# A change to a kernel

A Trainium2 kernel in Tile. Each change is traced through the code before it is run; then its result is given, and at the end why.

## The inputs

From the reference program:

~~~python
D_MODEL = 1024
BATCH = 1
SEQ = 256
DEPTH = 2
GRID_W = 64
N_GROUPS = 4
GROUP_W = D_MODEL // N_GROUPS
NA_HEADS = 4
NA_HEAD_DIM = GROUP_W // NA_HEADS
WIN_H = 8
WIN_W = 16
RWKV_HEADS = 4
RWKV_HEAD_DIM = GROUP_W // RWKV_HEADS
DECAY_LORA = 32
AAA_LORA = 32
GATE_LORA = 64
LN_X_EPS = 64e-5
POOL_GROUPS = 4
POOL_CH = GROUP_W // POOL_GROUPS
POOL_WINDOWS = (2, 4, 8, 16)
CONV_K = 3
FFN_DIM = 7 * D_MODEL // 2
N_EXPERTS = 8
TOP_K = 2
EXPERT_FFN = 7 * D_MODEL // 2
MOE_BLOCK = 256
N_DENSE = (DEPTH + 1) // 2
N_MOE = DEPTH // 2
RMS_EPS = 1e-6
RW_SHIFT_W = 3 * GROUP_W + DECAY_LORA + AAA_LORA
IN_W = 3 * GROUP_W + RW_SHIFT_W + GATE_LORA + GROUP_W + 3 * GROUP_W
kernel_name = 'hybrid_parallel_groups_encoder'
_drawn_inputs = setup_inputs
def setup_inputs(seed: int = 0) -> dict:
    key = jax.random.key(seed)
    keys = iter(jax.random.split(key, 32))
    def nrm(shape, std):
        return std * jax.random.normal(next(keys), shape, jnp.float32)
    def unif(shape, lo, hi):
        return jax.random.uniform(next(keys), shape, jnp.float32, lo, hi)
    G, L = GROUP_W, DEPTH
    return {
        'x': nrm((BATCH, SEQ, D_MODEL), 1.0),
        'c': nrm((BATCH, D_MODEL), 1.0),
        'ada_w': nrm((L, D_MODEL, 6 * D_MODEL), 0.5 * D_MODEL ** -0.5),
        'ada_b': nrm((L, 6 * D_MODEL), 0.02),
        'norm_g': 1.0 + nrm((L, 4, D_MODEL), 0.05),
        'w_in': nrm((L, D_MODEL, IN_W), D_MODEL ** -0.5),
        'w_out': nrm((L, N_GROUPS * G, D_MODEL), (N_GROUPS * G) ** -0.5),
        'na_rpb': nrm((L, NA_HEADS, 2 * WIN_H - 1, 2 * WIN_W - 1), 0.05),
        'rw_mu': unif((L, 2, RW_SHIFT_W), 0.0, 1.0),
        'rw_w0': unif((L, 2, G), -6.0, -1.0),
        'rw_w2': nrm((L, 2, DECAY_LORA, G), 0.5 * DECAY_LORA ** -0.5),
        'rw_a0': nrm((L, 2, G), 0.1),
        'rw_a2': nrm((L, 2, AAA_LORA, G), 0.5 * AAA_LORA ** -0.5),
        'rw_k_k': 0.85 + nrm((L, G), 0.05),
        'rw_k_a': 1.0 + nrm((L, G), 0.05),
        'rw_r_k': nrm((L, RWKV_HEADS, RWKV_HEAD_DIM), 0.1),
        'rw_lnx_w': 1.0 + nrm((L, G), 0.05),
        'rw_lnx_b': nrm((L, G), 0.02),
        'rw_g2': nrm((L, GATE_LORA, G), GATE_LORA ** -0.5),
        'pool_w': nrm((L, POOL_GROUPS, POOL_CH, POOL_CH), POOL_CH ** -0.5),
        'pool_scale': 1.0 + nrm((L, G), 0.1),
        'conv_w': nrm((L, CONV_K, G), CONV_K ** -0.5),
        'ffn_w1': nrm((N_DENSE, D_MODEL, FFN_DIM), D_MODEL ** -0.5),
        'ffn_w3': nrm((N_DENSE, D_MODEL, FFN_DIM), D_MODEL ** -0.5),
        'ffn_w2': nrm((N_DENSE, FFN_DIM, D_MODEL), FFN_DIM ** -0.5),
        'router_w': nrm((N_MOE, D_MODEL, N_EXPERTS), D_MODEL ** -0.5),
        'moe_w1': nrm((N_MOE, N_EXPERTS, D_MODEL, EXPERT_FFN), D_MODEL ** -0.5),
        'moe_w3': nrm((N_MOE, N_EXPERTS, D_MODEL, EXPERT_FFN), D_MODEL ** -0.5),
        'moe_w2': nrm((N_MOE, N_EXPERTS, EXPERT_FFN, D_MODEL), EXPERT_FFN ** -0.5),
    }
def setup_inputs(seed=0):
    import zlib
    import numpy as np
    out = dict(_drawn_inputs(seed))
    spreads = {}
    factors = {'na_rpb': 5.584, 'rw_w2': 4.566, 'rw_a0': 2.911, 'rw_lnx_w': 3.311, 'rw_lnx_b': 8.0}
    for name, (base, spread) in spreads.items():
        noise = np.random.default_rng([zlib.crc32(name.encode()), seed]).standard_normal(out[name].shape)
        drawn = base * np.exp(spread * noise) if base else spread * noise
        out[name] = __import__('jax').numpy.asarray(drawn.astype(out[name].dtype))
    for name, factor in factors.items():
        out[name] = (out[name] * factor).astype(out[name].dtype)
    return out
~~~

## The kernel

This version passes the check below. Parts that the changes do not touch are left out, as marked.

~~~python
from contextlib import ExitStack
import numpy as np
import concourse.bass as bass
import concourse.tile as tile
from concourse import mybir
from concourse._compat import with_exitstack
F32 = mybir.dt.float32
F32R = mybir.dt.float32r
U8 = mybir.dt.uint8
I32 = mybir.dt.int32
BF = mybir.dt.bfloat16
U32 = mybir.dt.uint32
AF = mybir.ActivationFunctionType
OP = mybir.AluOpType
AX = mybir.AxisListType
PSUM = bass.MemoryType.PSUM
T = 256
D = 1024
KB = D // 128
RMS_EPS = 1e-6
LN_X_EPS = 64e-5
DECAY = -0.6065306597126334
NE = 8
FFN_IT = 14
CAP = 96
NG = CAP // 32
SUP = (256, 256, 256, 128)
NCH = 42
NOV = 5
WINDOWS = (2, 4, 8, 16)
SH_M, SC_M, GT_M, SH_F, SC_F, GT_F = range(6)
_PC = [("mu", 14), ("w0", 4), ("a0", 4), ("kk", 2), ("ka", 2), ("rk", 2), ("lnw", 2), ("lnb", 2),
       ("ps", 2), ("cw", 6), ("ng", 32), ("ab", 48)]
PCO = {}
_o = 0
for _n, _w in _PC:
    PCO[_n] = _o
    _o += _w
NPC = _o
_CST = [("ident", 128), ("i2", 64), ("bones", 128), ("bones64", 128), ("m1s", 256), ("m1i", 128), ("m3", 256),
        ("iota", 128), ("it8", 8), ("tris", 128),
        ("ones", 128)]
CSO = {}
_o = 0
for _n, _w in _CST:
    CSO[_n] = (_o, _w)
    _o += _w
NCST = _o
NLV = 5
NSLOT = 47
MRAW = 6
FV = (2, 4, 3)
ORDER = (('00zzzzqqqaqaq0a00a0a0a00000pp00a000a00000pa00f000a00af00000a0000rcarf00rfrffccrcfffffo11gf'
# ... lines 54 to 56 left out
SWITCH = (0, 0)
FSTART = 1
HK = 3
HOLD = (1, 4)
HADA = 16
LATE = (3,)
XNA = (0,)
APARTS = (1, 1, 2, 2)
XPOS = 1
# ... lines 66 to 101 left out
        sb, tb = s[:, None] // b, t2[None] // b
# ... lines 103 to 109 left out
def kernel_body(ctx, tc, x, cc, cst, cst2, msk, ada, pcol, lora, poolw, rpb, win, winl, wout,
                               ffn, router, moe, out, stop=None):
    nc = tc.nc
    pe, act, dve, pool = nc.tensor, nc.scalar, nc.vector, nc.gpsimd
    per = ctx.enter_context(tc.tile_pool(name="per", bufs=1))
    wp = ctx.enter_context(tc.tile_pool(name="wp", bufs=2))
    psum = ctx.enter_context(tc.tile_pool(name="psum", bufs=4, space=PSUM))
    def pa(name="pa"):
        return psum.tile([128, 512], F32, name=name, tag="A", bufs=4)
    def pb(name="pb"):
        return psum.tile([128, 512], F32, name=name, tag="B", bufs=4)
    cs = per.tile([128, NCST], F32, name="cs")
    mk = per.tile([128, (NLV + 1) * 256], U8, name="mk")
    xr = per.tile([128, 2, D], F32, name="xr")
    row2 = per.tile([128, 2 * D], F32, name="row2")
    cB, gtB = row2[:, 0:D], row2[:, D:2 * D]
    pcs = [per.tile([128, NPC], F32, name=f"pcs{l}") for l in range(2)]
    mods = [per.tile([128, 6, KB], F32, name=f"mods{l}") for l in range(2)]
    gcol = [per.tile([128, 4, KB], F32, name=f"gcol{l}") for l in range(2)]
    epsc = per.tile([128, 3], F32, name="epsc")
    rt = per.tile([128, KB * NE + 128], F32, name="rt")
    identr = per.tile([128, 128], F32R, name="identr")
    trisb = per.tile([128, 128], BF, name="trisb")
    onesb = per.tile([128, 128], BF, name="onesb")
# ... lines 134 to 138 left out
    def C(n):
        o, w = CSO[n]
        return cs[:, o:o + w]
    ident = C("ident")
    def P(l, n, i=0, w=1):
        return pcs[l][:, PCO[n] + i:PCO[n] + i + w]
    def mm(o, a, b, start=True, stop=True):
        pe.matmul(o, a, b, start=start, stop=stop)
    def mm3(o, ah, al, bh, bl, start, stop):
        pe.matmul(o, ah, bh, start=start, stop=False)
        pe.matmul(o, ah, bl, start=False, stop=False)
        pe.matmul(o, al, bh, start=False, stop=stop)
    NOSYNC = mybir.DependencyInfo(mybir.DependencyClass.NoSync, mybir.DependencyReason.DATA)
    hold = {"free": 0, "n": 0, "ada": 0, "act": None, "dve": None}
    def hold_from(free, n, a, d):
        hold.update(free=free, n=n, ada=HADA, act=a, dve=d)
    def held(a_ops, d_ops):
        if hold["free"] > 0:
            hold["free"] -= 1
        elif hold["n"] > 0:
            hold["n"] -= 1
            for ops, by in ((a_ops, hold["act"]), (d_ops, hold["dve"])):
                for i in ops if by is not None else ():
                    tc.add_manual_dep(i.ins, by.ins.name, NOSYNC, reason="behind the nearer work")
    NR, NH = 3, 2
    xw = {"pool": None, "r": 0, "h": 0, "nr": 0, "nh": 0, "front": iter(())}
    def slot(kind, base, extra, tag, dt, name, width):
        if xw["pool"] is not None and xw[kind] % (base + extra) >= base:
            return xw["pool"].tile([128, width], dt, name=name, tag="x" + tag, bufs=extra)
        return wp.tile([128, width], dt, name=name, tag=tag, bufs=base)
    def raw_chunk(src, w=2048, parts=1):
        raw = next(xw["front"], None)
        if raw is None:
            xw["r"] += 1
            raw = slot("r", NR, xw["nr"], "raw", F32, "raw", 2048)
        for q in range(parts):
            c = slice(q * w // parts, (q + 1) * w // parts)
            nc.sync.dma_start(raw[:, c], src[:, c])
        return raw
    def chunk(src, w=2048, parts=1):
        raw = raw_chunk(src, w, parts)
        ops, his, los = ([], []), [], []
        for q in range(w // 1024):
            c = slice(q * 1024, (q + 1) * 1024)
            xw["h"] += 1
            hi = slot("h", 2 * NH, 2 * xw["nh"], "hi", F32R, "whi", 1024)
            lo = slot("h", 2 * NH, 2 * xw["nh"], "lo", F32R, "wlo", 1024)
            ops[0].append(act.activation(hi, raw[:, c], AF.Copy))
            ops[1].append(dve.tensor_sub(lo, raw[:, c], hi.bitcast(F32)))
            his.append(hi)
            los.append(lo)
        held(*ops)
        def pieces(ts):
            def piece(j, n):
                h = j * 2 // n
                j -= h * n // 2
                return ts[h][:, j * 2048 // n:(j + 1) * 2048 // n]
            return piece
        return pieces(his), pieces(los)
    def extra(st, nr, nh):
        xw.update(pool=st.enter_context(tc.tile_pool(name="xw", bufs=1, reuse_waits="tile")), r=0, h=0, nr=nr, nh=nh)
        st.callback(lambda: xw.update(pool=None))
    def split(hi, lo, src):
        act.activation(hi, src, AF.Copy)
        dve.tensor_sub(lo, src, hi.bitcast(F32))
    def bcast_col(dst, col, mk_=None):
        for hf in range(2):
            p = (mk_ or pb)("bc")
            for j in range(4):
                mm(p[:, j * 128:(j + 1) * 128],
                   col[:, 4 * hf + j:4 * hf + j + 1].to_broadcast([128, 128]), ident)
            act.activation(dst[:, hf * 512:(hf + 1) * 512], p, AF.Copy)
    def ada_chunk(l, v, ch, parts=1):
        raw = raw_chunk(ada[l, v, ch], parts=parts)
        js = slice(2 * ch, 2 * ch + 2)
        for j in range(2):
            k = 2 * ch + j
# ... lines 216 to 218 left out
            if hold["ada"] > 0:
                hold["ada"] -= 1
                tc.add_manual_dep(r.ins, hold["dve"].ins.name, NOSYNC, reason="behind the nearer work")
# ... lines 222 to 228 left out
    def ada_vec(l, v):
        for ch in range(4):
            ada_chunk(l, v, ch)
    pin = {"last": None, "pl": None}
    def use_lnexp():
        pl = act.preload_act_table_set("natural_log_exp_and_others")
        if pin["last"] is not None:
            tc.add_manual_dep(pl.ins, pin["last"].ins.name, NOSYNC, reason="table set after its last user")
        pin["pl"] = pl
    def after_pl(i):
        if pin["pl"] is not None:
            tc.add_manual_dep(i.ins, pin["pl"].ins.name, NOSYNC, reason="table set before its first user")
            pin["pl"] = None
        return i
    def other_set(i):
        pin["last"] = i
    def rsqrt_of(dst, src, scale, eps):
        after_pl(act.activation(dst, src, AF.Ln, scale=scale, bias=eps))
        act.activation(dst, dst, AF.Exp, scale=-0.5)
    def rstd_of(parts):
        rs = per.tile([128, 2], F32, name="rs", tag="rs", bufs=2)
        ss = per.tile([128, 2, 2], F32, name="ss", tag="ss", bufs=2)
        for tb in range(2):
            for i, ap in enumerate(parts[tb]):
                j = per.tile([128, 512], BF, name="junk", tag="junk", bufs=2)
                act.activation(j, ap, AF.Square, accum_out=ss[:, tb, i:i + 1])
            r = rs[:, tb:tb + 1]
            dve.tensor_add(r, ss[:, tb, 0:1], ss[:, tb, 1:2])
            rsqrt_of(r, r, 1.0 / D, epsc[:, 0:1])
        return rs
    HALF = [slice(0, 512), slice(512, 1024)]
    def x_halves():
        return [[xr[:, tb, h] for h in HALF] for tb in range(2)]
    def h_transposed(l, w, v_sh, al):
        HH, HL = [], []
        rs = rstd_of(x_halves())
        xn = [[None, None] for _ in range(2)]
        for tb in range(2):
# ... lines 267 to 272 left out
        for k2 in range(KB // 2):
# ... lines 274 to 287 left out
            if k2 == HK:
                hold_from(*HOLD, a, d)
            HH.append(hh)
            HL.append(hl)
        return HH, HL
    def v4(ap):
        return ap.rearrange("p (n f) -> p n f", n=4)
    def residual(ys, dst=None):
        rs = rstd_of(ys)
        for tb in range(2):
            for i, y in enumerate(ys[tb]):
                dve.tensor_mul(y, y, gtB[:, HALF[i]])
            for i, y in enumerate(ys[tb]):
                xh = xr[:, tb, HALF[i]]
                dve.scalar_tensor_tensor(xh, y, rs[:, tb:tb + 1], xh, op0=OP.mult, op1=OP.add)
                if dst is not None:
                    (nc.sync, act)[i].dma_start(dst[:, tb, HALF[i]], xh)
    def mixer(l, fillers):
        with ExitStack() as st:
            mp = st.enter_context(tc.tile_pool(name=f"mix{l}", bufs=1, reuse_waits="tile"))
            def slot_(name, dt=F32):
                return mp.tile([128, 512], dt, name=name, tag="s", bufs=NSLOT)
            def et(name, dt=F32):
                return slot_(name, dt).rearrange("p (e t) -> p e t", e=2)
            def n8(name):
                return slot_(name).rearrange("p (n f) -> p n f", n=8)
            def bd4(name):
                b = slot_(name).rearrange("p (n h t) -> p n h t", n=4, h=2)
                pool.memset(b[0:64, :, 1, :], 0.0)
                pool.memset(b[64:128, :, 0, :], 0.0)
                return b
            def flat(b, n):
                return b[:, n].rearrange("p h t -> p (h t)")
            HS = [slice(0, 64), slice(64, 128)]
            def put_bd(b, src):
                for h in range(2):
                    act.activation(b[HS[h], :, h, :], src[HS[h]], AF.Copy)
            lr = mp.tile([128, 5, T], F32, name="lr")
            pw = mp.tile([128, 2, 128], F32, name="pw")
            c2 = mp.tile([128, 2, 512], F32, name="c2")
            zr = mp.tile([128, 7, T + 2], F32, name="zr")
            omu = mp.tile([128, 14], F32, name="omu")
            hw0 = mp.tile([128, 4], F32, name="hw0")
            ha0 = mp.tile([128, 4], F32, name="ha0")
            oka = mp.tile([128, 2], F32, name="oka")
# ... lines 333 to 341 left out
            def z_pair(ci, mk_, nb=2):
                if nb == 1:
                    hi, lo = chunk(winl[l], 1024)
                else:
                    hi, lo = chunk(win[l, ci])
                p = mk_("z").rearrange("p (b t) -> p b t", b=2)
                for b in range(nb):
                    for k in range(KB):
                        mm3(p[:, b, :], hi(b * KB + k, 16), lo(b * KB + k, 16), hh[k // 2][:, k % 2, :],
                            hl[k // 2][:, k % 2, :], k == 0, k == KB - 1)
                return p
            def shifted(b, e):
                return zr[:, b, 0:T] if e == 0 else zr[:, b, 2:T + 2]
            def cur(b):
                return zr[:, b, 1:T + 1]
            p = z_pair(0, pb, nb=1)
            act.activation(zr[:, 6, 1:T + 1], p[:, 0, :], AF.Copy)
            lin = mp.tile([128, 2, T], F32, name="lin")
# ... lines 360 to 366 left out
            def z_rwkv(i):
                p = z_pair(i, pb)
                act.activation(zr[:, 2 * i:2 * i + 2, 1:T + 1], p, AF.Copy)
            st_r = {}
            def zmix(b, name):
                z = et(name)
                for e in range(2):
                    act.activation(z[:, e, :], cur(b), AF.Identity, scale=omu[:, e * 7 + b:e * 7 + b + 1])
                    dve.scalar_tensor_tensor(z[:, e, :], shifted(b, e), P(l, "mu", e * 7 + b), z[:, e, :],
                                             op0=OP.mult, op1=OP.add)
                return z
# ... lines 378 to 393 left out
            def rw_prep(hp):
# ... lines 395 to 419 left out
                dve.scalar_tensor_tensor(kn, zk, P(l, "kk", hp), iv, op0=OP.mult, op1=OP.mult)
# ... lines 421 to 425 left out
                def c4(ap):
                    return ap.rearrange("p e (c t) -> p e c t", c=4)
# ... lines 428 to 437 left out
                B = {n: [] for n in "ABKV"}
# ... lines 439 to 450 left out
            def b4(ap):
                return ap.to_broadcast([128, 4] + list(ap.shape[2:]))
            bk = {}
            def rw_core(hp):
                R = st_r[hp]
# ... lines 456 to 518 left out
                for i in range(4):
                    for e in range(2):
# ... lines 521 to 525 left out
                        t_ = mp.tile([128, 128], F32, name="tU", tag="tU", bufs=2)
# ... lines 527 to 529 left out
                        if i < 3:
                            tc_ = c * 64 + (63 if e == 0 else 0)
                            dec = R["eP"][:, e, tc_:tc_ + 1]
                            if i:
                                sd = mp.tile([128, 128], F32, name="sd", tag="sd", bufs=2)
# ... lines 535 to 581 left out
            late = []
            def out_proj(ci, y, first, last, half=None):
                bs = (0, 1) if half is None else (half,)
                yh, yl = et("yhi", F32R), et("ylo", F32R)
# ... lines 586 to 595 left out
                def block(tb):
                    ts = slice(tb * 128, (tb + 1) * 128)
                    for hf in range(2):
                        for j, b in enumerate(bs):
                            i = 2 * j + hf
                            mm3(ya[tb, hf], yh[:, b, ts], yl[:, b, ts], hi(i, 4), lo(i, 4),
                                first and j == 0, last and b == 1)
# ... lines 603 to 613 left out
            Y = {}
            def attention():
# ... lines 616 to 640 left out
                for qb in range(2):
                    qs = slice(qb * 128, (qb + 1) * 128)
                    sm = mp.tile([128, 2, 4], F32, name="sm", tag="sm", bufs=2)
# ... lines 644 to 681 left out
            def wide(name):
                return mp.tile([128, 2, T + 32], F32, name=name, tag="wide", bufs=3)
            def pooling():
                PD = 16
# ... lines 686 to 714 left out
            def conv():
# ... lines 716 to 731 left out
                for b in range(2):
                    act.activation(y[:, b, :], pr[:, b, 0:T], AF.Identity, scale=P(l, "cw", b))
                    for k in (1, 2):
                        dve.scalar_tensor_tensor(y[:, b, :], pr[:, b, k:k + T], P(l, "cw", 2 * k + b), y[:, b, :],
                                                 op0=OP.mult, op1=OP.add)
                dve.tensor_mul(y, y, b_)
                yield
            yrw = et("yrw")
            def fill(n):
                for _ in range(n):
                    if fillers:
                        fillers.pop(0)()
                        yield
            def outs():
                yield from out_proj(0, Y["a"], True, False)
                yield from out_proj(1, Y["c"], False, False)
                yield from out_proj(2, Y["d"], False, False)
                yield from out_proj(3, yrw, False, False, 0)
            def front():
# ... lines 751 to 764 left out
                if l == 0:
                    mraw = raw_chunk(msk, (NLV + 1) * 256)
                    act.activation(mk, mraw[:, :(NLV + 1) * 256], AF.Copy)
                    nc.sync.dma_start(pcs[1], pcol[1])
                    pool.memset(rt[:, KB * NE:], 0.0)
                    nc.sync.dma_start(rt[:, 0:KB * NE], router)
                    act.activation(identr, ident, AF.Copy)
                    act.activation(trisb, C("tris"), AF.Copy)
                    act.activation(onesb, C("ones"), AF.Copy)
                yield
            def gate_row():
                if l == 0:
                    bcast_col(gtB, gcol[l][:, 1, :])
                yield
# ... lines 779 to 783 left out
            def step(k):
                n = parts[k]
                if n is None:
                    return
                if not seen[k]:
                    for j in needs.get(k, ""):
# ... lines 790 to 792 left out
                        else:
                            while parts[j] is not None:
                                step(j)
                seen[k] += 1
                if k == "1" and seen[k] > SWITCH[l] or k == "o":
                    bk[1] = pb
                if next(n, StopIteration) is StopIteration:
                    parts[k] = None
            for k in ORDER[l] + "zq0apcfgr1o":
                step(k)
            for k in "zq0apcfgr1o":
                while parts[k] is not None:
                    step(k)
            for _ in out_proj(3, yrw, False, True, 1):
                pass
            residual([[ya[tb, 0], ya[tb, 1]] for tb in range(2)])
    def ffn_layer(l, fillers):
        with ExitStack() as st:
            extra(st, 4, 2)
            fp = st.enter_context(tc.tile_pool(name="ffn", bufs=2, reuse_waits="tile"))
            hal = lambda n, dt=F32: fp.tile([128, 2, T], dt, name=n, tag=n, bufs=2 if n == "hf" else 4)
# ... lines 814 to 816 left out
            def up(it):
                g = []
                for w in range(2):
                    hi, lo = chunk(ffn[it, w])
                    p = pb(f"g{w}").rearrange("p (b t) -> p b t", b=2)
                    for b in range(2):
                        for k in range(KB):
                            mm3(p[:, b, :], hi(b * KB + k, 16), lo(b * KB + k, 16), hh[k // 2][:, k % 2, :],
                                hl[k // 2][:, k % 2, :], k == 0, k == KB - 1)
                    g.append(p)
                sg = fp.tile([128, 2, T], F32, name="sg")
                other_set(act.activation(sg, g[0], AF.Silu))
                dve.tensor_mul(sg, sg, g[1])
                ah = fp.tile([128, 2, T], F32R, name="ah")
                al = fp.tile([128, 2, T], F32R, name="al")
                split(ah, al, sg)
                return ah, al
            def down(it, ah, al):
                hi, lo = chunk(ffn[it, 2])
                for tb in range(2):
                    ts = slice(tb * 128, (tb + 1) * 128)
                    for hf in range(2):
                        for b in range(2):
                            mm3(ya[tb][hf], ah[:, b, ts], al[:, b, ts], hi(2 * b + hf, 4), lo(2 * b + hf, 4),
                                it == 0 and b == 0, it == FFN_IT - 1 and b == 1)
            prev = None
            done = 0
            for it in range(FFN_IT):
                a = up(it)
                if prev is not None:
                    down(it - 1, *prev)
                prev = a
                while done < nf and done * (FFN_IT - FSTART) < (it + 1 - FSTART) * nf:
                    fillers[done]()
                    done += 1
# ... lines 852 to 856 left out
    def moe_router(l):
        rtg = per.tile([128, KB * NE + 128], F32, name="rtg")
        pool.memset(rtg[:, KB * NE:], 0.0)
        dve.tensor_mul(rtg[:, 0:KB * NE].rearrange("p (k e) -> p k e", e=NE),
                       rt[:, 0:KB * NE].rearrange("p (k e) -> p k e", e=NE),
                       gcol[l][:, 2, :, None].to_broadcast([128, KB, NE]))
        lb = per.tile([128, NE], F32, name="lb")
        rtr.append((rtg, lb))
    def moe_shift(l):
        lb = rtr[0][1]
        p = pb("lb")[:, 0:128]
        for k in range(KB):
            mm(p, mods[l][:, SH_F, k:k + 1].to_broadcast([128, 128]), rt[:, k * NE:k * NE + 128],
               k == 0, k == KB - 1)
        act.activation(lb, p[:, 0:NE], AF.Copy)
    def moe_layer(l):
        with ExitStack() as st:
            ep = st.enter_context(tc.tile_pool(name="moe", bufs=2, reuse_waits="tile"))
            one = st.enter_context(tc.tile_pool(name="moe1", bufs=1, reuse_waits="tile"))
            ring = ["raw"] * NR + ["half"] * (2 * NH) + ["m"] * MRAW
            mw = {"n": 0}
            def weights(src, first=None):
                kind = ring[mw["n"] % len(ring)]
                mw["n"] += 1
                if kind == "half":
                    hs = [wp.tile([128, 1024], F32, name="mw" + t, tag=t, bufs=2 * NH) for t in ("hi", "lo")]
                    for i, h in enumerate(hs):
                        nc.sync.dma_start(h, src[:, i * 1024:(i + 1) * 1024])
                    return lambda c, n: hs[c // 1024][:, c % 1024:c % 1024 + n]
                if kind == "raw":
                    t = wp.tile([128, 2048], F32, name="mw", tag="raw", bufs=NR)
                else:
                    t = ep.tile([128, 2048], F32, name="mw", tag="mw", bufs=MRAW)
                nc.sync.dma_start(t, src)
                return lambda c, n: t[:, c:c + n]
            hh = one.tile([128, 2, D], F32R, name="hh")
            hl = one.tile([128, 2, D], F32R, name="hl")
            rtg, lb = rtr[0]
            moe_shift(l)
            m8 = one.tile([128, 2, 8], F32, name="m8")
            i8 = one.tile([128, 2, 8], U32, name="i8")
            lg = one.tile([128, 2, NE], F32, name="lg")
            pls = []
            hTs = one.tile([128, 2, 2, 4, 128], F32, name="hT", tag="yhl")
            for tb in range(2):
# ... lines 902 to 912 left out
                for k in range(KB):
                    mm(pl, hT[k // 4][:, k % 4, :], rtg[:, k * NE:k * NE + 128], k == 0, k == KB - 1)
                pls.append(pl)
            rs = rstd_of(x_halves())
            for tb in range(2):
# ... lines 918 to 921 left out
            sel1 = one.tile([128, 2, NE], F32, name="sel1")
            sel2 = one.tile([128, 2, NE], F32, name="sel2")
            selb = one.tile([128, 2, NE], BF, name="selb")
            gate = one.tile([128, 2, NE], F32, name="gate")
            gw = one.tile([128, 2, 4], F32, name="gw")
            posm = one.tile([128, 2, NE], F32, name="posm")
# ... lines 928 to 931 left out
            dve.tensor_add(selb, sel1, sel2)
            pp = pa("pos")
            mm(pp[:, 0:8], trisb, selb[:, 0, :])
            mm(pp[:, 8:16], trisb, selb[:, 1, :], True, False)
            mm(pp[:, 8:16], onesb, selb[:, 0, :], False, True)
            dve.scalar_tensor_tensor(posm, pp[:, 0:16].rearrange("p (b e) -> p b e", b=2), 1.0, selb,
                                     op0=OP.add, op1=OP.mult)
            yac = one.tile([128, 2, D], F32, name="yac")
            gsl = one.tile([128, NE + NOV, NG], F32, name="gsl")
            def natural():
                for tb in range(2):
                    act.activation(hh[:, tb, :], xr[:, tb, :], AF.Identity, scale=rs[:, tb:tb + 1])
                    for c in HALF:
                        dve.scalar_tensor_tensor(hl[:, tb, c], xr[:, tb, c], rs[:, tb:tb + 1],
                                                 hh[:, tb, c].bitcast(F32), op0=OP.mult, op1=OP.subtract)
            def gates():
                dve.tensor_sub(gw[:, :, 0], m8[:, :, 1], m8[:, :, 0])
                act.activation(gw[:, :, 1], gw[:, :, 0], AF.Exp)
                dve.tensor_scalar(gw[:, :, 2], gw[:, :, 1], 1.0, None, op0=OP.add)
                dve.reciprocal(gw[:, :, 2], gw[:, :, 2])
                dve.tensor_mul(gw[:, :, 3], gw[:, :, 1], gw[:, :, 2])
                for tb in range(2):
                    dve.tensor_scalar(gate[:, tb, :], sel1[:, tb, :], gw[:, tb, 2:3], None, op0=OP.mult)
                    dve.scalar_tensor_tensor(gate[:, tb, :], sel2[:, tb, :], gw[:, tb, 3:4], gate[:, tb, :],
                                             op0=OP.mult, op1=OP.add)
            def gather(cols, w):
                xe = ep.tile([128, KB, w], F32, name="xe", tag="xe", bufs=2)
                def step(k2):
                    p = pa("gx").rearrange("p (j t) -> p j t", j=2)
                    for j in range(2):
                        ks = slice((2 * k2 + j) * 128, (2 * k2 + j + 1) * 128)
                        n = 0
                        for s in (hh, hl):
# ... lines 965 to 967 left out
                    for j in range(2):
                        k = 2 * k2 + j
                        act.activation(xe[:, k, :], p[:, j, 0:w], AF.Identity, scale=gcol[l][:, 2, k:k + 1],
                                       bias=mods[l][:, SH_F, k:k + 1])
                return xe, [lambda k2=k2: step(k2) for k2 in range(KB // 2)]
            def onehot(dst, ps):
                for tb in range(2):
                    dve.tensor_scalar(dst[:, tb, :], C("iota")[:, 0:CAP], ps[:, tb:tb + 1], None, op0=OP.is_equal)
            def slot_map(x):
                x.oT = one.tile([128, NG, T], F32R, name="oT", tag="oT")
                oh4 = one.tile([128, 2, NG, 4, 32], F32, name="oh4", tag="oh4")
                io = C("iota")[:, 0:CAP].rearrange("p (g s) -> p g s", g=NG)[:, :, None, :].to_broadcast(
                    [128, NG, 4, 32])
                for tb in range(2):
                    dve.tensor_scalar(oh4[:, tb], io, x.pos[:, tb:tb + 1], None, op0=OP.is_equal)
                rows = oh4.rearrange("p b g q s -> p b g (q s)")
                def gate_of():
                    p = pa("sg")
                    for g in range(NG):
                        for tb in range(2):
                            mm(p[:, g:g + 1], rows[:, tb, g], x.gate[:, tb:tb + 1], tb == 0, tb == 1)
                    dve.tensor_copy(gsl[:, x.gi, :], p[:, 0:NG])
                def turn_map(g):
                    p = pa("ohT")
                    for tb in range(2):
                        pe.transpose(p[:, tb * 128:(tb + 1) * 128], rows[:, tb, g], ident)
                    act.activation(x.oT[:, g, :], p[:, 0:T], AF.Copy)
                return [gate_of] + [lambda g=g: turn_map(g) for g in range(NG)]
            class Expert:
                def __init__(self, src, pos, gate, gi, xe, eo):
                    self.src, self.pos, self.gate, self.gi, self.xe, self.eo = src, pos, gate, gi, xe, eo
                    self.y = None
            def up(x, s, tasks):
                w = SUP[s]
                kk = 256 // w
                n0 = sum(KB * SUP[i] // 256 for i in range(s))
                us = [pb("u") for _ in range(NG)]
                for n in range(KB // kk):
                    pc = weights(x.src(n0 + n))
                    for i in range(kk):
                        k = n * kk + i
                        for g in range(NG):
                            for j in range(4):
                                mm(us[g][32 * j:32 * j + 32, 0:2 * w],
                                   x.xe[:, k, x.eo + 32 * g:x.eo + 32 * g + 32],
                                   pc((i * 4 + j) * 2 * w, 2 * w), k == 0, k == KB - 1)
                    if tasks:
                        tasks.pop(0)()
                while tasks:
                    tasks.pop(0)()
                return us
            def gated(s, us):
                w = SUP[s]
                sgs = []
                for u in us:
                    sg = ep.tile([128, 256], F32, name="sg", tag="sg", bufs=2 * NG)[:, 0:w]
                    other_set(act.activation(sg, u[:, 0:w], AF.Silu))
                    dve.tensor_mul(sg, sg, u[:, w:2 * w])
                    sgs.append(sg)
                return sgs
            def turn(s, sgs, aT, g):
                nb = SUP[s] // 128
                p = pa("aT").rearrange("p (b t) -> p b t", b=4)
                for b in range(nb):
                    pe.transpose(p[:, b], sgs[g][:, b * 128:(b + 1) * 128], ident)
                act.activation(aT[:, g, 0:nb], p[:, 0:nb], AF.Copy)
            def down(x, s, aT):
                if s == 0:
                    x.y = [pa(f"y{g}") for g in range(NG)]
                r0 = sum(SUP[:s]) // 128
                last = s == len(SUP) - 1
                for b in range(SUP[s] // 128):
                    for jp in range(2):
                        pc = weights(x.src(28 + (r0 + b) * 2 + jp))
                        for g in range(NG):
                            for q in range(4):
                                h, pr = q // 2, q % 2
                                j = 2 * jp + pr
                                mm(x.y[g][32 * q:32 * q + 32, :], aT[:, g, b, 32 * j:32 * j + 32],
                                   pc(pr * D + h * 512, 512), s == 0 and b == 0 and jp == 0,
                                   last and b == SUP[s] // 128 - 1 and jp == 1)
            def outputs(x):
                x.yhl = one.tile([128, 2, NG, 512], F32R, name="yhl", tag="yhl")
                for g in range(NG):
                    gs = gsl[:, x.gi, g:g + 1]
                    act.activation(x.yhl[:, 0, g, :], x.y[g], AF.Identity, scale=gs)
                    dve.scalar_tensor_tensor(x.yhl[:, 1, g, :], x.y[g], gs, x.yhl[:, 0, g, :].bitcast(F32),
                                             op0=OP.mult, op1=OP.subtract)
            def back(x, tb, first):
                ps = [pa("cb0"), pa("cb1")]
                for m in range(2):
                    for g in range(NG):
                        for h in range(2):
                            hs = slice(64 * h, 64 * h + 64)
                            mm(ps[h], x.oT[hs, g, tb * 128:(tb + 1) * 128], x.yhl[hs, m, g, :],
                               m == 0 and g == 0, m == 1 and g == NG - 1)
                for h in range(2):
                    y = yac[:, tb, HALF[h]]
                    if first:
                        act.activation(y, ps[h], AF.Copy)
                    else:
                        dve.tensor_add(y, y, ps[h])
            def finish_tasks(x, first):
                outputs(x)
                return [lambda tb=tb: back(x, tb, first) for tb in range(2)]
            cand = one.tile([128, 16], F32, name="cand")
            oc = one.tile([128, 8], F32, name="oc")
            oi = one.tile([128, 8], U32, name="oi")
            of = one.tile([128, 8], I32, name="of")
            ox = one.tile([128, 8], I32, name="ox")
            oif = one.tile([128, 8], F32, name="oif")
            osec = one.tile([128, 8], F32, name="osec")
            def count():
                p = pa("cnt")
                mm(p[:, 0:8], onesb, selb[:, 0, :], True, False)
                mm(p[:, 0:8], onesb, selb[:, 1, :], False, True)
                dve.tensor_scalar(cand[:, 0:8], p[:, 0:8], float(-CAP), None, op0=OP.add)
                dve.tensor_scalar(cand[:, 8:16], p[:, 0:8], float(-2 * CAP), None, op0=OP.add)
                dve.max(oc, cand)
                dve.max_index(oi, oc, cand)
                dve.tensor_scalar(of, oc, 0.0, None, op0=OP.is_gt)
                dve.tensor_copy(oif, oi)
                dve.tensor_scalar(osec, oif, 7.5, None, op0=OP.is_gt)
                dve.scalar_tensor_tensor(oif, osec, -8.0, oif, op0=OP.mult, op1=OP.add)
                dve.tensor_scalar(ox, oif, float(NCH), None, op0=OP.mult)
                dve.tensor_scalar(osec, osec, float(CAP), float(CAP), op0=OP.mult, op1=OP.add)
            def fixed(e):
                return lambda n: moe[e * NCH + n]
            xes = {}
            def prepare(pr):
                oh = ep.tile([128, 2, 2, CAP], F32R, name="oh", tag="oh", bufs=2)
                for j in range(2):
                    onehot(oh[:, :, j, :], posm[:, :, 2 * pr + j])
                if pr == 0:
                    natural()
                xe, steps = gather(oh.rearrange("p b j s -> p b (j s)"), 2 * CAP)
                for j in range(2):
                    xes[2 * pr + j] = (xe, j * CAP)
                return steps
            def run(units, extra_tasks=None):
                prev = None
                tasks = []
                for x, s, first in units:
                    aT = None
                    if prev is not None:
                        px, ps_, psg, pfirst = prev
                        aT = ep.tile([128, NG, 2, 128], F32, name="aT", tag="aT", bufs=2)
                        tasks = [lambda g=g: turn(ps_, psg, aT, g) for g in range(NG)] + tasks
                    if s == 2:
                        tasks += slot_map(x)
                    if extra_tasks is not None:
                        tasks += extra_tasks(x, s)
                    us = up(x, s, tasks)
                    tasks = []
                    sg = gated(s, us)
                    if prev is not None:
                        down(px, ps_, aT)
                        if ps_ == len(SUP) - 1:
                            tasks = finish_tasks(px, pfirst)
                    prev = (x, s, sg, first)
                px, ps_, psg, pfirst = prev
                aT = ep.tile([128, NG, 2, 128], F32, name="aT", tag="aT", bufs=2)
                for g in range(NG):
                    turn(ps_, psg, aT, g)
                down(px, ps_, aT)
                for f in finish_tasks(px, pfirst):
                    f()
            for f in prepare(0):
                f()
            gates()
            count()
            def more(x, s):
                e = x.gi
                if e % 2 == 1 and e + 1 < NE:
                    if s == 1:
                        return prepare((e + 1) // 2)
                if e == NE - 1 and s == 0:
                    return [lambda: bcast_col(gtB, gcol[l][:, 3, :], pa)]
                return []
            def units():
                for e in range(NE):
                    x = Expert(fixed(e), posm[:, :, e], gate[:, :, e], e, *xes[e])
                    for s in range(len(SUP)):
                        yield x, s, e == 0
            run(units(), more)
            def over(i):
                ov = nc.values_load(of[0:1, i:i + 1], min_val=0, max_val=1)
                with tc.If(ov > 0):
                    base = nc.sync.value_load(ox[0:1, i:i + 1], min_val=0, max_val=(NE - 1) * NCH)
                    def src(n):
                        return moe[bass.ds(base + n, 1)].rearrange("o p f -> p (o f)")
                    es = one.tile([128, NE], F32, name="es", tag="es")
                    dve.tensor_scalar(es, it8, oif[:, i:i + 1], None, op0=OP.is_equal)
                    pe2 = one.tile([128, 2, 2], F32, name="pe2", tag="pe2")
                    tmp = one.tile([128, NE], F32, name="etmp", tag="etmp")
                    for tb in range(2):
                        for q, a in ((0, posm), (1, gate)):
                            dve.scalar_tensor_tensor(tmp, a[:, tb, :], 1.0, es, op0=OP.mult, op1=OP.mult,
                                                     accum_out=pe2[:, q, tb:tb + 1])
                    dve.tensor_scalar(pe2[:, 0, :], pe2[:, 0, :], osec[:, i:i + 1], None, op0=OP.subtract)
                    oh = ep.tile([128, 2, CAP], F32R, name="oho", tag="oh", bufs=2)
                    onehot(oh, pe2[:, 0, :])
                    xe, steps = gather(oh, CAP)
                    for f in steps:
                        f()
                    x = Expert(src, pe2[:, 0, :], pe2[:, 1, :], NE + i, xe, 0)
                    run(((x, s, False) for s in range(len(SUP))))
                    if i < NOV - 1:
                        over(i + 1)
# ... lines 1177 to 1184 left out
    for ch in range(4):
# ... lines 1186 to 1189 left out
        if ch == 2:
            nc.sync.dma_start(cs[:, 0:128], cst[:, 0:128])
    mixer(0, [lambda v=v, ch=ch: ada_chunk(0, v, ch) for v in FV for ch in range(4)])
    if stop == 1:
        nc.sync.dma_start(out, xr)
        return
    ffn_layer(0, [lambda v=v: v() for v in
                  [lambda v=v: ada_vec(0, v) for v in range(2, 6) if v not in FV] +
                  [lambda v=v: ada_vec(1, v) for v in (SC_M, SH_M, GT_M, SC_F, SH_F, GT_F)]])
    if stop == 2:
        nc.sync.dma_start(out, xr)
        return
    mixer(1, [lambda: moe_router(1)])
    if stop == 3:
        nc.sync.dma_start(out, xr)
        return
    moe_layer(1)
def _pack(inp):
    g = {k: np.asarray(v) for k, v in inp.items()}
    L = 2
# ... lines 1210 to 1215 left out
    def colw(a, n):
        return a.reshape(a.shape[:-1] + (n, 128))
    pc = np.zeros((L, 128, NPC), f)
    def put(l, n, a):
        a = np.moveaxis(a, -1, 0).reshape(128, -1)
        pc[l, :, PCO[n]:PCO[n] + a.shape[1]] = a
    for l in range(L):
        mu = np.zeros((2, 896), f)
# ... lines 1224 to 1226 left out
        put(l, "a0", colw(g["rw_a0"][l], 2))
        put(l, "kk", colw(g["rw_k_k"][l], 2))
        put(l, "ka", colw(g["rw_k_a"][l], 2))
        put(l, "rk", colw(g["rw_r_k"][l].reshape(256), 2))
        put(l, "lnw", colw(g["rw_lnx_w"][l], 2))
        put(l, "lnb", colw(g["rw_lnx_b"][l], 2))
        put(l, "ps", colw(g["pool_scale"][l], 2))
        put(l, "cw", colw(g["conv_w"][l], 2))
        put(l, "ng", colw(g["norm_g"][l], 8))
        put(l, "ab", colw(g["ada_b"][l].reshape(6, D), 8))
    o["pcol"] = pc
    lo = np.zeros((L, 128, 5, 256), f)
    for e in range(2):
# ... lines 1240 to 1244 left out
    for q in range(4):
        s = slice((q % 2) * 64, (q % 2) * 64 + 64)
        pw[:, s, q // 2, s] = g["pool_w"][:, q]
    o["poolw"] = pw
# ... lines 1249 to 1258 left out
    w = g["w_in"]
    blk = lambda c: w[:, :, c:c + 128].reshape(L, KB, 128, 128).transpose(0, 2, 1, 3)
    R0, P0, C0 = 768, 1664, 1920
    pairs = [(R0, R0 + 128), (R0 + 256, R0 + 384), (R0 + 512, R0 + 640), (0, 128), (256, 384), None,
             (P0, P0 + 128), (C0, C0 + 128), (C0 + 256, C0 + 384), (C0 + 512, C0 + 640)]
    wi = np.zeros((L, 10, 128, 2048), f)
    for i, pr in enumerate(pairs):
        if pr is None:
            wi[:, i] = w[:, :, 512:768].reshape(L, KB, 128, 256).transpose(0, 2, 1, 3).reshape(L, 128, 2048)
        else:
            wi[:, i] = np.stack([blk(pr[0]), blk(pr[1])], axis=2).reshape(L, 128, 2048)
    o["win"] = wi
    o["winl"] = blk(R0 + 768).reshape(L, 128, 1024)
# ... lines 1272 to 1283 left out
    n, c0 = 0, 0
    for w in SUP:
        a = w13[..., c0:c0 + w].transpose(1, 2, 3, 4, 0, 5).reshape(NE, KB, 128, 8 * w)
        kk = 256 // w
        mo[:, n:n + KB // kk] = a.reshape(NE, KB // kk, kk, 128, 8 * w).transpose(0, 1, 3, 2, 4).reshape(
            NE, KB // kk, 128, 2048)
        n, c0 = n + KB // kk, c0 + w
    for r in range(7):
        for jp in range(2):
            a = w2[:, jp, :, r * 128:(r + 1) * 128]
            mo[:, n] = a.transpose(0, 2, 1, 3).reshape(NE, 128, 2048)
            n += 1
    o["moe"] = mo.reshape(NE * NCH, 128, 2048)
    return {k: np.ascontiguousarray(v) for k, v in o.items()}
_INS = ["x", "cc", "cst", "cst2", "msk", "ada", "pcol", "lora", "poolw", "rpb", "win", "winl", "wout", "ffn",
        "router", "moe"]
def kernel(**inputs):
# ... lines 1301 to 1306 left out
    for name in _INS:
        a = packed[name]
        arrays[f"in_{name}_dram"] = a
        args.append(nc.dram_tensor(f"in_{name}_dram", a.shape, mybir.dt.from_np(a.dtype),
                                   kind="ExternalInput").ap())
    args.append(nc.dram_tensor("out_0_dram", (128, 2, D), F32, kind="ExternalOutput").ap())
    with _tile.TileContext(nc) as tc:
        kernel_body(tc, *args)
    r = _run(nc, [arrays], core_ids=[0])
# ... lines 1316 to 1318 left out
~~~

## The check

Each version is built for the chip and then run in the instruction-level simulator with its race detector on. The run must end, and the outputs must be finite and agree with the reference within bounds. A version can fail by a data race, a semaphore race, a deadlock, NaN or inf, wrong values, a read of memory that it has not written, or a refusal by the build. The simulator fills memory that was never written with NaN and refuses most reads of bytes that still belong to an earlier tile. Tile gives a tile its slot at its first write; tiles of one tag take their slots in the order in which the code first writes them, while other ready work may be reordered; a deadlock over slots is found when the kernel is built. The race detector takes semaphore waits and drains, with what follows from them, as order. Queue order serves between TensorE's matmuls and transposes, except in the row-tile case below; on another engine it does not order a compute instruction's write after an earlier compute instruction's read, whatever the distance. It also counts as data races, when nothing orders them, two engines on one PSUM bank and 32-partition quadrant, reads included; two matmuls from different row tiles of one tiling mode into one bank and quadrant; and two Pool instructions in which different Q7 cores both read or both write the same 16 partitions, the cores being counted from each operand's start partition. A wait on an engine's compute instruction covers its earlier compute instructions. Most reads of SBUF or PSUM bytes last written under another tensor's name are refused, padding included.

## Change 1, to the kernel above

~~~diff
--- before.py
+++ after.py
@@ -27,6 +27,8 @@
 SUP = (256, 256, 256, 128)
 NCH = 42
 NOV = 5
+GB = 2
+BATCH = 4
 WINDOWS = (2, 4, 8, 16)
 SH_M, SC_M, GT_M, SH_F, SC_F, GT_F = range(6)
 _PC = [("mu", 14), ("w0", 4), ("a0", 4), ("kk", 2), ("ka", 2), ("rk", 2), ("lnw", 2), ("lnb", 2),
@@ -994,25 +996,38 @@
                     act.activation(x.oT[:, g, :], p[:, 0:T], AF.Copy)
                 return [gate_of] + [lambda g=g: turn_map(g) for g in range(NG)]
             class Expert:
-                def __init__(self, src, pos, gate, gi, xe, eo):
+                def __init__(self, src, pos, gate, gi, xe, eo, n=None):
                     self.src, self.pos, self.gate, self.gi, self.xe, self.eo = src, pos, gate, gi, xe, eo
-                    self.y = None
+                    self.y, self.n, self.reg = None, n, None
+                def rest(self, f):
+                    if self.n is None:
+                        f()
+                        return
+                    if self.reg is None:
+                        self.reg = nc.values_load(self.n, engines=(mybir.EngineType.PE,), min_val=0, max_val=2 * T)
+                    with tc.If(self.reg > 32 * GB):
+                        f()
             def up(x, s, tasks):
                 w = SUP[s]
                 kk = 256 // w
                 n0 = sum(KB * SUP[i] // 256 for i in range(s))
                 us = [pb("u") for _ in range(NG)]
-                for n in range(KB // kk):
-                    pc = weights(x.src(n0 + n))
+                def part(n, pc, gs):
                     for i in range(kk):
                         k = n * kk + i
-                        for g in range(NG):
+                        for g in gs:
                             for j in range(4):
                                 mm(us[g][32 * j:32 * j + 32, 0:2 * w],
                                    x.xe[:, k, x.eo + 32 * g:x.eo + 32 * g + 32],
                                    pc((i * 4 + j) * 2 * w, 2 * w), k == 0, k == KB - 1)
-                    if tasks:
-                        tasks.pop(0)()
+                for m in range(0, KB // kk, BATCH):
+                    pcs_ = []
+                    for n in range(m, m + BATCH):
+                        pcs_.append((n, weights(x.src(n0 + n))))
+                        part(*pcs_[-1], range(GB))
+                        if tasks:
+                            tasks.pop(0)()
+                    x.rest(lambda: [part(n, pc, range(GB, NG)) for n, pc in pcs_])
                 while tasks:
                     tasks.pop(0)()
                 return us
@@ -1036,16 +1051,20 @@
                     x.y = [pa(f"y{g}") for g in range(NG)]
                 r0 = sum(SUP[:s]) // 128
                 last = s == len(SUP) - 1
+                def part(b, jp, pc, gs):
+                    for g in gs:
+                        for q in range(4):
+                            h, pr = q // 2, q % 2
+                            j = 2 * jp + pr
+                            mm(x.y[g][32 * q:32 * q + 32, :], aT[:, g, b, 32 * j:32 * j + 32],
+                               pc(pr * D + h * 512, 512), s == 0 and b == 0 and jp == 0,
+                               last and b == SUP[s] // 128 - 1 and jp == 1)
+                pcs_ = []
                 for b in range(SUP[s] // 128):
                     for jp in range(2):
-                        pc = weights(x.src(28 + (r0 + b) * 2 + jp))
-                        for g in range(NG):
-                            for q in range(4):
-                                h, pr = q // 2, q % 2
-                                j = 2 * jp + pr
-                                mm(x.y[g][32 * q:32 * q + 32, :], aT[:, g, b, 32 * j:32 * j + 32],
-                                   pc(pr * D + h * 512, 512), s == 0 and b == 0 and jp == 0,
-                                   last and b == SUP[s] // 128 - 1 and jp == 1)
+                        pcs_.append((b, jp, weights(x.src(28 + (r0 + b) * 2 + jp))))
+                        part(*pcs_[-1], range(GB))
+                x.rest(lambda: [part(*a, range(GB, NG)) for a in pcs_])
             def outputs(x):
                 x.yhl = one.tile([128, 2, NG, 512], F32R, name="yhl", tag="yhl")
                 for g in range(NG):
@@ -1055,12 +1074,16 @@
                                              op0=OP.mult, op1=OP.subtract)
             def back(x, tb, first):
                 ps = [pa("cb0"), pa("cb1")]
-                for m in range(2):
-                    for g in range(NG):
-                        for h in range(2):
-                            hs = slice(64 * h, 64 * h + 64)
-                            mm(ps[h], x.oT[hs, g, tb * 128:(tb + 1) * 128], x.yhl[hs, m, g, :],
-                               m == 0 and g == 0, m == 1 and g == NG - 1)
+                def part(m, g):
+                    for h in range(2):
+                        hs = slice(64 * h, 64 * h + 64)
+                        mm(ps[h], x.oT[hs, g, tb * 128:(tb + 1) * 128], x.yhl[hs, m, g, :],
+                           m == 0 and g == 0, m == 1 and g == GB - 1)
+                near = [(m, g) for m in range(2) for g in range(GB)]
+                for a in near[:-1]:
+                    part(*a)
+                x.rest(lambda: [part(m, g) for m in range(2) for g in range(GB, NG)])
+                part(*near[-1])
                 for h in range(2):
                     y = yac[:, tb, HALF[h]]
                     if first:
@@ -1074,6 +1097,7 @@
             oc = one.tile([128, 8], F32, name="oc")
             oi = one.tile([128, 8], U32, name="oi")
             of = one.tile([128, 8], I32, name="of")
+            nt = one.tile([128, NE], I32, name="nt")
             ox = one.tile([128, 8], I32, name="ox")
             oif = one.tile([128, 8], F32, name="oif")
             osec = one.tile([128, 8], F32, name="osec")
@@ -1081,6 +1105,7 @@
                 p = pa("cnt")
                 mm(p[:, 0:8], onesb, selb[:, 0, :], True, False)
                 mm(p[:, 0:8], onesb, selb[:, 1, :], False, True)
+                dve.tensor_copy(nt, p[:, 0:8])
                 dve.tensor_scalar(cand[:, 0:8], p[:, 0:8], float(-CAP), None, op0=OP.add)
                 dve.tensor_scalar(cand[:, 8:16], p[:, 0:8], float(-2 * CAP), None, op0=OP.add)
                 dve.max(oc, cand)
@@ -1146,7 +1171,7 @@
                 return []
             def units():
                 for e in range(NE):
-                    x = Expert(fixed(e), posm[:, :, e], gate[:, :, e], e, *xes[e])
+                    x = Expert(fixed(e), posm[:, :, e], gate[:, :, e], e, *xes[e], nt[0:1, e:e + 1])
                     for s in range(len(SUP)):
                         yield x, s, e == 0
             run(units(), more)
~~~

### Trace

1. The hunks, in the diff's order.
- Constants: `GB = 2`, `BATCH = 4`; `NG = CAP // 32 = 3`.
- `Expert`: gains `n`, `reg` and `rest`; one PE register per expert from `values_load`; `tc.If(self.reg > 64)` around `f`.
- `up`: groups 0, 1 run as before; the matmuls into `us[2]` (tag B) move into an If after each batch of 4 chunks; ring tags `raw`, `hi`, `lo`, `mw`.
- `down`: the matmuls into `x.y[2]` (tag A) move into an If.
- `back`: the `g = 2` matmuls into `ps[h]` move into an If; the stop flag moves to `g == GB - 1`.
- `nt`: new I32 tile `[128, 8]` in pool `one`.
- `count`: `dve.tensor_copy(nt, p[:, 0:8])` from PSUM.
- `units`: passes `nt[0:1, e:e + 1]` as `n`.

2. `nt` and the register. `count()` runs before `run(units(), more)`, so all of `nt` is written under its own name before the first load. The copy has one PSUM input, a 4-byte SBUF output, and whole numbers up to 256. Its VectorE neighbour, `tensor_scalar(cand[:, 0:8], p[:, 0:8], ...)`, reads the same bank from the same engine. `max_val = 512` covers the count. `p` is `onesb` times `selb` over both token blocks, the tokens per expert.

3. Which way does the If go? 256 tokens choose 2 experts each: 512 picks over 8 experts, mean 64. The counts sum to 512. For the If to be taken by all eight, each would need at least 65, a sum of 520 > 512. So at least one fixed expert has a count of at most 64 and skips every `rest`, for any input. The skipped branch is certain and must be traced.

4. Loop bounds in `up`. For s = 0, 1, 2: w = 256, kk = 1, 8 chunks, m = 0 and 4, n = 0..3 and 4..7. For s = 3: w = 128, kk = 2, 4 chunks, m = 0, n = 0..3, k = 0..7. No n passes `KB // kk`. For group 2, `k == 0` falls in the first If and `k == KB - 1` in the last, under the same register, so the accumulation group runs whole or not at all. The lambda over `pcs_` is called at once inside `rest`, so it binds the current batch.

5. Do the longer-held weight chunks exhaust the ring? The ring is 3 `raw`, 4 `half`, 6 `m`: 13 entries, equal to `bufs` 3, 4 and 6. A batch holds 4 consecutive entries until its If ends. Entries 0..3 are raw, raw, raw, half; 4..7 are half, half, half, m; 12..15 are m, raw, raw, raw. Any 4 consecutive entries take distinct slots, and no entry inside the batch waits on a release inside the same batch. `down` holds at most 4 too (b = 0, 1 by jp = 0, 1). No slot cycle here.

6. PSUM tags. Tag B has 4 slots, `up` takes 3 per unit. `us[2]` now gets its first write, and so its slot, inside the If. First unit: `us[0]`, `us[1]`, `us[2]` take three slots. Second unit: `us[0]` takes the fourth, `us[1]` and `us[2]` need two of the first unit's, released after `gated`, which is traced before the second `up`. No release depends on work after the If. Tag A: `x.y[0..2]` hold 3 slots from `down(x, 0)` to `outputs`; `x.y[2]` is first written in the If, after the `turn` tiles are done. In `back`, `outputs(x)` has freed the `y` slots and `ps[0]`, `ps[1]` are first written outside the If. No cycle shows in the printed lines. Whether the builder accepts an If with a register on PE alone, and a first write inside it, is not printed; the Trainium skill does not say.

7. `back`, flags. `near = [(0,0), (0,1), (1,0), (1,1)]`. `(0,0)` carries start, the If adds `(0,2)` and `(1,2)` with neither flag, `(1,1)` carries stop outside the If. Both branches give one start and one stop. h = 0 and h = 1 are different row tiles and write different tiles, `cb0` and `cb1`. When skipped, the dropped term is `x.oT[:, 2]` times `x.yhl[:, m, 2]`, and `yhl` group 2 is not read.

8. Is the threshold right? `posm` is `(prefix + 1) * selb`, and the one-hot compares it with `iota[:, 0:CAP]`. `_constants` is partly left out, so whether `iota` starts at 0 or 1 is not printed. With `iota` from 1, slot 64 (group 2) holds position 65 and `> 64` is exact. `count` treats `count - CAP > 0` as overflow, which fits 96 positions in 96 slots, and unselected tokens have `posm = 0`; both fit `iota` from 1. The arithmetic closes.

9. Who writes `us[2]` when the If is skipped? The only writer is `mm(us[g][32 * j:32 * j + 32, 0:2 * w], ...)` for `g` in `range(GB, NG)`, inside the If. `gated` is unchanged and outside the If of `rest`: `for u in us:` then `act.activation(sg, u[:, 0:w], AF.Silu)` and `dve.tensor_mul(sg, sg, u[:, w:2 * w])`. It runs for all three entries. For a skipping expert at s = 0, ScalarE reads `us[2][:, 0:256]`, which nothing has written under this tile.

10. What is in that bank? Tag B's four slots have been cycled by `pb` tiles through both mixers, the dense layer and `moe_shift`, so the bytes were last written by an earlier tile. If expert 0 skips, its `us[2]` lands on a bank last used by an earlier `pb` tile of the mixer. If a later expert skips first, the bank holds an earlier unit's `u` tile. All `us` share the string `"u"`, yet each is a separate `psum.tile` call, and the simulator refuses most reads of bytes that still belong to an earlier tile. The Trainium skill, page "PSUM — Partial Sum Buffer", states that PSUM data persists until overwritten, so on the chip the read would return old finite values; that is what the change relies on, and the check does not allow it.

11. The same pattern in `outputs`. `act.activation(x.yhl[:, 0, g, :], x.y[g], AF.Identity, scale=gs)` runs for `g in range(NG)`, outside the If, while `x.y[2]` is written only in `down`'s `rest`. A skipping expert reads a tag A bank held by an earlier `pa` tile. This comes four units after the read in step 9.

12. Remaining places. `turn` for g = 2 reads `sgs[2]`, written by `gated`, so it adds no new fault. Overflow experts in `over` have `n = None`, and `rest` calls `f()` directly, so they write all three groups. The removed loops carried no explicit waits. `nt` adds 32 bytes per partition. Eight PE registers are loaded, one per expert, each used by up to 13 Ifs (7 in `up`, 4 in `down`, 2 in `back`).

13. Weighing. The values would be right if stale group 2 data were tolerated, since `back` never reads it in the skipped branch. A refusal or a deadlock around the PE-only If is possible but rests on builder behaviour that is not printed. The read in step 9 is certain on every schedule, because step 3 shows that some expert skips. The forecast is a failure at `act.activation(sg, u[:, 0:w], AF.Silu)` on `us[2]` for the first expert with at most 64 tokens: a read of PSUM bytes that still belong to an earlier tile.

Verdict before the run: it reads memory that it has not written, or goes out of bounds (chance of passing: 17 in 100).

### Result

The version read memory that it had not written, or went out of bounds.

~~~text
RuntimeError: Attempt to read data for psum tensor u_6973 (id: 304) accessed memory that's potentially conflicting with
  - hT_6826 (line 122, id: 294)
~~~

## Trying a fix

Step 9 found it: `u_6973` (id 304) is `us[2]` under a skipped If; bytes still belong to `hT_6826` (id 294, line 122). Step 11 names the same slip in `x.y[2]`. Both need an unconditional first write; zeroing at allocation keeps every `rest` and its skipped matmuls.

~~~diff
--- before.py
+++ after.py
@@ -1013,4 +1013,7 @@
                 n0 = sum(KB * SUP[i] // 256 for i in range(s))
                 us = [pb("u") for _ in range(NG)]
+                if x.n is not None:
+                    for u in us[GB:]:
+                        dve.memset(u[:, 0:2 * w], 0.0)
                 def part(n, pc, gs):
                     for i in range(kk):
@@ -1050,4 +1053,7 @@
                 if s == 0:
                     x.y = [pa(f"y{g}") for g in range(NG)]
+                    if x.n is not None:
+                        for y in x.y[GB:]:
+                            dve.memset(y, 0.0)
                 r0 = sum(SUP[:s]) // 128
                 last = s == len(SUP) - 1
~~~

A skipped group 2 now reads as zeros in `gated` and `outputs`; a taken one is overwritten by its start matmuls. The first write of group 2 moves ahead of groups 0 and 1, but still three tag B tiles per unit and three `y` tiles fit four slots, with releases traced earlier. The remaining risk is a later fault in the PE-only Ifs, which the stopped run never reached, or the new VectorE-to-PE order into them. Chance of passing: 80 in 100.

The patched version passed the check.

The run confirms that an unconditional write of group 2 lets this version pass; it was not run on a chip. The fault is cured: both tiles hold defined zeros when skipped. The `x.y` hunk was not tested alone. The memsets also run when the If is taken, and PE then waits for VectorE. The forecast's "never reached" is false for the two Ifs of the first `up`: they precede the refused read.

## Why change 1 failed

The check's rule decides the case: most reads of SBUF or PSUM bytes last written under another tensor's name are refused, and the `act.activation` read of `us[2]` is one of them. Before the change, `for g in range(NG)` wrote every group's tile unconditionally, ahead of its readers in `gated` and `outputs`.

On a chip (not run) likely only the checker objects. The Trainium skill, page "PSUM — Partial Sum Buffer", says old data persists; in the failing version it reaches only `sgs[2]`, the PSUM tile of `turn` for g = 2 and `aT[:, 2]`, and the stale `x.y[2]` only `x.yhl` group 2; the matmuls that read `aT[:, 2]` and `x.yhl` group 2 sit in skipped Ifs.

The trace in hindsight. The trace's forecast was right. Steps 3 and 9 decided it. Step 10 is false in "last used by an earlier `pb` tile of the mixer": the message names an `hT` tile, likely the router's transpose tile in the left-out lines of `moe_layer`, so that step guessed. Its "finite" was not run. That owner makes expert 0 the likely skipper. Step 8 inferred `iota` from 1 with `_constants` partly left out. The first result settles step 6's doubt: the build took the PE-only If and found no slot deadlock. Step 11's second read is made legal in the patched version by the memset in `down`.

To carry over. When a change moves a tile's writes under `tc.If`, list every reader of that tile outside the If, and check whether the skipped branch can occur. If it can, the bytes that each such reader takes, where its read is of the kind that the check refuses, must be written under that tile's name before it on the skipped path too, or the reader must move under the same condition.
